# A change to a kernel

A Trainium2 kernel in Tile for eight cores. Each change is traced through the code before it is run; then its result is given, and at the end why.

## The inputs

From the reference program:

~~~python
D_MODEL = 1024
BATCH = 1
SEQ = 256
DEPTH = 1
N_HEADS = 8
HEAD_DIM = 128
ATTN_WIDTH = N_HEADS * HEAD_DIM
CONV_WIDTH = 1024
CONV_K = 3
MOBA_BLOCK = 256
MOBA_TOPK = 3
Q_CHUNK = 8
N_BUCKETS = 32
MAX_DISTANCE = 128
EPS = 1e-6
IN_WIDTHS = (ATTN_WIDTH, ATTN_WIDTH, ATTN_WIDTH, ATTN_WIDTH,
             CONV_WIDTH, CONV_WIDTH, CONV_WIDTH, CONV_WIDTH,
             D_MODEL, D_MODEL)
IN_COLS = sum(IN_WIDTHS)
IN_OFFSETS = tuple(int(o) for o in np.cumsum(IN_WIDTHS)[:-1])
kernel_name = "moba_shortconv_gated_hybrid_layer"
_drawn_inputs = setup_float32
def setup_float32(seed: int = 0) -> dict:
    key = jax.random.key(0)
    ks = jax.random.split(key, 13)
    nrm = jax.random.normal
    f32 = jnp.float32
    return {
        "x": nrm(ks[0], (BATCH, SEQ, D_MODEL), f32),
        "c": nrm(ks[1], (BATCH, D_MODEL), f32),
        "norm_g": 1.0 + 0.05 * nrm(ks[2], (DEPTH, D_MODEL), f32),
        "w_ada": 0.5 * D_MODEL ** -0.5 * nrm(ks[3], (DEPTH, D_MODEL, 3 * D_MODEL), f32),
        "b_ada": 0.1 * nrm(ks[4], (DEPTH, 3 * D_MODEL), f32),
        "w_in": D_MODEL ** -0.5 * nrm(ks[5], (DEPTH, D_MODEL, IN_COLS), f32),
        "conv_w": CONV_K ** -0.5 * nrm(ks[6], (DEPTH, CONV_K, CONV_WIDTH), f32),
        "w_o_attn": ATTN_WIDTH ** -0.5 * nrm(ks[7], (DEPTH, ATTN_WIDTH, D_MODEL), f32),
        "w_o_conv": CONV_WIDTH ** -0.5 * nrm(ks[8], (DEPTH, CONV_WIDTH, D_MODEL), f32),
        "w_out": D_MODEL ** -0.5 * nrm(ks[9], (DEPTH, D_MODEL, D_MODEL), f32),
        "rel_bias": 0.5 * nrm(ks[10], (N_BUCKETS, N_HEADS), f32),
        "final_g": 1.0 + 0.05 * nrm(ks[11], (D_MODEL,), f32),
    }
def setup_float32(seed=0):
    import zlib
    import numpy as np
    out = dict(_drawn_inputs(seed))
    spreads = {}
    factors = {'norm_g': 3.329, 'rel_bias': 4.818}
    for name, (base, spread) in spreads.items():
        noise = np.random.default_rng([zlib.crc32(name.encode()), seed]).standard_normal(out[name].shape)
        drawn = base * np.exp(spread * noise) if base else spread * noise
        out[name] = __import__('jax').numpy.asarray(drawn.astype(out[name].dtype))
    for name, factor in factors.items():
        out[name] = (out[name] * factor).astype(out[name].dtype)
    return out
def setup_inputs():
    return {k: jnp.asarray(v).astype(jnp.bfloat16) for k, v in setup_float32(0).items()}
~~~

## The kernel

This version passes the check below.

~~~python
import math
from contextlib import ExitStack
import ml_dtypes
import numpy as np
from concourse import bass, mybir
BF = mybir.dt.bfloat16
F32 = mybir.dt.float32
ALU = mybir.AluOpType
ACT = mybir.ActivationFunctionType
AX = mybir.AxisListType
MESH = ("core_a", "core_b", "hbm")
PAIR = ("core_a", "core_b")
MASK = -1.0e30
XK = ((0, 2), (2, 4), (4, 8))
CHUNKS = ((0, 64), (64, 64), (128, 64), (192, 64))
def input_shard_spec():
    return {
        "x": (None, MESH, None),
        "c": (None, MESH),
        "w_ada": (None, MESH, None),
        "conv_w": (None, None, PAIR),
        "w_o_attn": (None, PAIR, None),
        "w_o_conv": (None, PAIR, None),
        "w_out": (None, None, MESH),
        "rel_bias": (None, PAIR),
        "final_g": (MESH,),
    }
def _buckets(n):
    n = np.asarray(n)
    nf = np.maximum(n, 1).astype(np.float32)
    large = 16 + (np.log(nf / np.float32(16)) / np.float32(math.log(8.0)) * np.float32(16)).astype(np.int32)
    return np.where(n < 16, n, np.minimum(large, 31))
def _bucket_table():
    t = np.zeros((2, 33, 384), np.float32)
    for j in range(256):
        t[0, int(_buckets(255 - j)), j] = 1.0
    t[0, 32, 256:] = MASK
    t[1, 32, :] = MASK
    t[1, 32, 255] = 0.0
    return t.reshape(66, 384).astype(ml_dtypes.bfloat16)
def _role_table():
    t = np.zeros((2, 128, 4), np.float32)
    t[0, :, 0:3] = (1.0, 0.0, 128 ** -0.5)
    t[1, :, 0:3] = (0.0, 1.0, 1.0)
    return t.reshape(256, 4)
def _after(tc, later, earlier, why):
    tc.add_manual_dep(
        later.ins,
        earlier.ins.name,
        mybir.DependencyInfo(mybir.DependencyClass.Sync, mybir.DependencyReason.DATA),
        reason=why,
    )
def kernel(tc, ins, outs):
    nc = tc.nc
    out = outs[0]
    V, S, G, T, SY = nc.vector, nc.scalar, nc.gpsimd, nc.tensor, nc.sync
    x, c, norm_g, w_ada, b_ada, w_in = (ins[k] for k in ("x", "c", "norm_g", "w_ada", "b_ada", "w_in"))
    conv_w, w_oa, w_oc, w_out = (ins[k] for k in ("conv_w", "w_o_attn", "w_o_conv", "w_out"))
    rel_bias, final_g = ins["rel_bias"], ins["final_g"]
    oh_d = nc.inline_tensor(_bucket_table(), name="oh_tab")
    role_d = nc.inline_tensor(_role_table(), name="role_tab")
    groups = [list(range(8))]
    with (
        tc.sbuf_pool(name="sb", bufs=1) as sb,
        tc.psum_pool(name="ps", bufs=1) as ps,
    ):
        def bank(shape, dt, name):
            return ps.tile(shape, dt, name=name, tag="bank", bufs=8)
        def tile(shape, dt, name):
            return sb.tile(shape, dt, name=name)
        modp = tile([128, 16], F32, "modp")
        mod_all = tile([128, 8, 16], F32, "mod_all")
        gatep = tile([128, 8], F32, "gatep")
        gate_all = tile([128, 8, 8], F32, "gate_all")
        g_own = [tile([128, 2, 128], BF, f"g_own{t}") for t in range(2)]
        yp = [tile([128, 8, 128], BF, f"yp{t}") for t in range(2)]
        y_all = [tile([128, 8, 128], BF, f"y_all{t}") for t in range(2)]
        m_own = [tile([128, n], BF, f"m_own{i}") for i, (_, n) in enumerate(CHUNKS)]
        m_all = [tile([128, 8, 128], BF, f"m_all{t}") for t in range(2)]
        z_own = [tile([128, 64], BF, f"z_own{i}") for i in range(4)]
        z_all = [tile([128, 8, 128], BF, f"z_all{t}") for t in range(2)]
        sq = [tile([128, 2], F32, f"sq{t}") for t in range(2)]
        sq_all = [tile([128, 8, 2], F32, f"sq_all{t}") for t in range(2)]
        xs = [tile([128, 32 * (b - a)], BF, f"xs{i}") for i, (a, b) in enumerate(XK)]
        xa = [tile([128, 8, 32 * (b - a)], BF, f"xa{i}") for i, (a, b) in enumerate(XK)]
        x32 = tile([32, 8, 128], BF, "x32")
        xo = tile([32, 8, 128], BF, "xo")
        shared = [t[:] for t in (mod_all, gate_all, *xa, xo, *y_all, *m_all, *z_all, *sq_all)]
        with tc.manual_schedule():
            S.preload_act_table_set("natural_log_exp_and_others")
            pida = S.partition_id()
            oh = tile([33, 384], BF, "oh")
            S.dma_start(out=oh[:], in_=oh_d[bass.ds((pida & 1) * 33, 33), :])
            warm = tile([128, 512], BF, "warm")
            V.memset(warm[:], 0.0)
            brow = tile([128, 128], BF, "brow")
            V.memset(brow[:], 0.0)
            rel = tile([33, 2], BF, "rel")
            V.memset(rel[:], 1.0)
            ngr = tile([8, 128], BF, "ngr")
            S.dma_start(out=ngr[:], in_=norm_g[0].rearrange("(k p) -> k p", p=128))
            S.dma_start(out=rel[0:32, :], in_=rel_bias[:, :])
            role = tile([128, 4], F32, "role")
            ones = tile([128, 224], BF, "ones")
            V.memset(ones[:], 1.0)
            wada = tile([128, 3072], BF, "wada")
            x16 = tile([128, 256], BF, "x16")
            SY.dma_start(out=x16[:], in_=x[0].rearrange("r (q f) -> (r q) f", q=4))
            for a, b in ((0, 512), (512, 2048)):
                SY.dma_start(out=wada[:, a:b], in_=w_ada[0][:, a:b])
            ccol = tile([128, 1], BF, "ccol")
            G.dma_start(out=ccol[:], in_=c[0].unsqueeze(1))
            G.dma_start(out=brow[0:24, :], in_=b_ada[0].rearrange("(k p) -> k p", p=128))
            stack = ExitStack()
            cc = stack.enter_context(tc.collective(replica_groups=groups, shared_outs=shared, sems=12))
            ident = tile([128, 128], BF, "ident")
            G.affine_select(
                out=ident[:], in_=ones[:, 0:128], pattern=[[-1, 128]], compare_op=ALU.is_equal, fill=0.0,
                base=0, channel_multiplier=1,
            )
            blk = tile([128, 32], F32, "blk")
            G.affine_select(
                out=blk[:], in_=ones[:, 0:32], pattern=[[-4, 32]], compare_op=ALU.is_ge, fill=0.0,
                base=0, channel_multiplier=1,
            )
            G.affine_select(
                out=blk[:], in_=blk[:], pattern=[[4, 32]], compare_op=ALU.is_ge, fill=0.0,
                base=3, channel_multiplier=-1,
            )
            eps = tile([128, 1], F32, "eps")
            V.memset(eps[:], 1e-6)
            def send(i, dst, src):
                cc.remote_dma_broadcast_einops(dst[:], src[:], remote_sem=cc.sems[i], repeat="R p f -> S p R f")
            def recv(i, dst):
                cc.wait_inc(cc.sems[i], 16, acquire=[dst[:]])
            pid = SY.partition_id()
            w_v = w_in[0].rearrange("(k p) n -> p k n", p=128)
            w4 = [tile([128, 8, 256], BF, f"w4_{i}") for i in range(4)]
            def load4(i, ks=slice(0, 8)):
                par = pid & 1
                off = (par * 5120, par * 5120 + 1024, par * 2048 + 2048, par * 4096 + 3072)[i]
                return SY.dma_start(out=w4[i][:, ks, :], in_=w_v[:, ks, bass.ds(off + (pid >> 1) * 256, 256)])
            load4(0)
            junk = tile([128, 512], BF, "junk")
            ms = tile([128, 1], F32, "ms")
            V.tensor_tensor_reduce(
                out=junk[:, 0:256], in0=x16[:], in1=x16[:], scale=1.0 / 1024.0, scalar=0.25e-6,
                op0=ALU.mult, op1=ALU.add, accum_out=ms[:],
            )
            pwarm = bank([128, 512], F32, "pwarm")
            def spin(n, p=pwarm):
                T.matmul(p[:, 0:n], lhsT=warm[:, 0:128], rhs=warm[:, 0:n], start=True, stop=True)
            for _ in range(5):
                spin(512)
            px = bank([128, 2, 128], BF, "px")
            for j in range(2):
                T.transpose(px[:, j, :], x16[:, j * 128 : (j + 1) * 128], ident[:])
            spin(128)
            pss = bank([128, 32], F32, "pss")
            T.matmul(pss[:], lhsT=ms[:].to_broadcast([128, 128]), rhs=blk[:], start=True, stop=True)
            e = tile([128, 1], F32, "e")
            S.activation(e[:], ccol[:], ACT.Exp, scale=-1.0)
            var = tile([128, 32], F32, "var")
            S.activation(var[:], pss[:], ACT.Ln)
            rs = tile([128, 32], F32, "rs")
            S.activation(rs[:], var[:], ACT.Exp, scale=-0.5)
            S.dma_start(out=role[:], in_=role_d[bass.ds((pida & 1) * 128, 128), :])
            S.preload_act_table_set("exp_and_others")
            sc = tile([128, 1], BF, "sc")
            V.tensor_scalar(out=e[:], in0=e[:], scalar1=1.0, scalar2=None, op0=ALU.add)
            V.reciprocal(e[:], e[:])
            V.tensor_tensor(out=sc[:], in0=ccol[:], in1=e[:], op=ALU.mult)
            pm = bank([128, 16], F32, "pm")
            id8 = tile([128, 24], BF, "id8")
            V.tensor_scalar(out=id8[:], in0=ident[:, 0:24], scalar1=0.125, scalar2=None, op0=ALU.mult)
            spin(512)
            def cols(lo, hi):
                for b in range(lo, hi):
                    T.matmul(
                        pm[:, b : b + 1], lhsT=wada[:, b * 128 : (b + 1) * 128], rhs=sc[:], start=(b == 0), stop=False
                    )
            cols(0, 4)
            cols(4, 16)
            T.matmul(pm[:], lhsT=brow[:], rhs=id8[:, 0:16], start=False, stop=True)
            for i, (a, b) in enumerate(XK):
                if i == 2:
                    i_mod = V.tensor_copy(out=modp[:], in_=pm[:])
                q = (b - a) // 2
                V.tensor_tensor(
                    out=xs[i][:].rearrange("p (q c r) -> p q c r", q=q, c=2),
                    in0=px[:].rearrange("p c (r q) -> p q c r", q=4)[:, a // 2 : b // 2],
                    in1=rs[:].unsqueeze(1).unsqueeze(1).to_broadcast([128, q, 2, 32]), op=ALU.mult,
                )
            send(0, mod_all, modp)
            recv(0, mod_all)
            for i in range(3):
                send(8 + i, xa[i], xs[i])
                recv(8 + i, xa[i])
            sel = tile([32, 224], BF, "sel")
            G.affine_select(
                out=sel[:], in_=ones[0:32, :], pattern=[[-1, 224]], compare_op=ALU.is_equal, fill=0.0,
                base=96, channel_multiplier=1,
            )
            u = [tile([128, 258], BF, f"u{h}") for h in range(2)]
            for h in range(2):
                G.memset(u[h][:, 0:2], 0.0)
            png = bank([128, 8], BF, "png")
            spin(512)
            spin(128)
            T.transpose(png[:], ngr[:], ident[0:8, 0:8])
            erow = tile([2, 384], BF, "erow")
            _after(tc, load4(1, slice(0, 2)), i_mod, "keep the first exchanges ahead of the weight stream")
            load4(1, slice(2, 4))
            load4(1, slice(4, 8))
            load4(3, slice(0, 4))
            toep = tile([128, 2, 256], BF, "toep")
            pe2 = bank([2, 384], F32, "pe2")
            T.matmul(pe2[:], lhsT=rel[:], rhs=oh[:], start=True, stop=True)
            S.copy(erow[:], pe2[:])
            for _ in range(3):
                spin(512)
            ng = tile([128, 8], F32, "ng")
            V.tensor_copy(out=ng[:], in_=png[:])
            mods = tile([128, 16], F32, "mods")
            V.tensor_reduce(out=mods[:], in_=mod_all[:].rearrange("p r b -> p b r"), axis=AX.X, op=ALU.add)
            gs = tile([128, 8], F32, "gs")
            V.scalar_tensor_tensor(out=gs[:], in0=mods[:, 8:16], scalar=1.0, in1=ng[:], op0=ALU.add, op1=ALU.mult)
            hT = [tile([128, 256], BF, f"hT{k}") for k in range(8)]
            def modulate(k):
                i = min(k // 2, 2)
                a = (k - XK[i][0]) * 32
                src = xa[i][:, :, a : a + 32]
                dst = hT[k][:].rearrange("p (R r) -> p R r", r=32)
                if k % 4 != 1:
                    V.tensor_scalar(
                        out=dst, in0=src, scalar1=gs[:, k : k + 1], scalar2=mods[:, k : k + 1], op0=ALU.mult, op1=ALU.add
                    )
                else:
                    S.activation(dst, src, ACT.Identity, scale=gs[:, k : k + 1], bias=mods[:, k : k + 1])
            for k in range(8):
                modulate(k)
            pidv = V.partition_id()
            def proj(i, h, p=None, ks=range(8)):
                p = p or bank([128, 256], F32, f"pj{i}{h}")
                for k in ks:
                    T.matmul(
                        p[:], lhsT=w4[i][:, k, h * 128 : (h + 1) * 128], rhs=hT[k][:], start=(k == 0), stop=(k == 7)
                    )
                return p
            qT = [tile([128, 256], BF, f"qT{h}") for h in range(2)]
            kT = [tile([128, 256], BF, f"kT{h}") for h in range(2)]
            yc = tile([128, 2, 256], BF, "yc")
            pq = [bank([128, 256], F32, f"pq{h}") for h in range(2)]
            for k in range(8):
                for h in range(2):
                    proj(0, h, pq[h], (k,))
            for h in range(2):
                er = erow[h : h + 1, :]
                SY.dma_start(
                    out=toep[:, h, :], in_=bass.AP(er.tensor, er.offset + 127, [list(er.ap[0]), [-1, 128], [1, 256]])
                )
            rt = tile([128, 6], BF, "rt")
            SY.dma_start(out=rt[:].rearrange("p (j h) -> p j h", h=2), in_=conv_w[0].rearrange("j (h p) -> p j h", p=128))
            load4(3, slice(4, 8))
            load4(2, slice(0, 4))
            load4(2, slice(4, 8))
            wo = tile([128, 2, 1024], BF, "wo")
            with tc.If((pid & 1) == 0) as cmp:
                SY.dma_start(out=wo[:], in_=w_oa[0].rearrange("(h p) n -> p h n", p=128))
            with cmp.Else():
                SY.dma_start(out=wo[:], in_=w_oc[0].rearrange("(h p) n -> p h n", p=128))
            SY.dma_start(out=wada[:, 2048:3072], in_=w_ada[0][:, 2048:3072])
            SY.dma_start(out=x32[:], in_=x[0].rearrange("r (S f) -> r S f", f=128))
            wm = [tile([128, 8, 128], BF, f"wm{i}") for i in range(2)]
            fg = tile([128, 128], BF, "fg")
            for i in range(2):
                if i == 1:
                    SY.dma_start(out=fg[:], in_=final_g[:].unsqueeze(0).to_broadcast([128, 128]))
                for ks in (slice(0, 8),) if i == 0 else (slice(0, 4), slice(4, 8)):
                    SY.dma_start(out=wm[i][:, ks, :], in_=w_v[:, ks, bass.ds(pid * 128 + 8192 + i * 1024, 128)])
            wout = tile([128, 8, 128], BF, "wout")
            wout_v = w_out[0].rearrange("(k p) n -> p k n", p=128)
            for h in range(2):
                S.activation(qT[h][:], pq[h][:], ACT.Copy, scale=role[:, 2:3])
            taps = tile([128, 6], F32, "taps")
            pk = [bank([128, 256], F32, f"pk{h}") for h in range(2)]
            for k in range(4):
                for h in range(2):
                    proj(1, h, pk[h], (k,))
            for h in range(2):
                p = proj(1, h, pk[h], range(4, 8))
                V.tensor_copy(out=kT[h][:], in_=p[:])
            V.tensor_tensor(out=u[0][:, 2:258], in0=qT[0][:], in1=kT[0][:], op=ALU.mult)
            V.tensor_scalar(out=taps[:], in0=rt[:, 0:6], scalar1=role[:, 1:2], scalar2=None, op0=ALU.mult)
            def first_tap(h):
                G.tensor_scalar(
                    out=yc[:, h, :], in0=u[h][:, 2:258], scalar1=taps[:, 4 + h : 5 + h], scalar2=role[:, 0:1],
                    op0=ALU.mult, op1=ALU.add,
                )
            def tap(j, a, b):
                V.scalar_tensor_tensor(
                    out=yc[:, 0, a:b], in0=u[0][:, j + a : j + b], scalar=taps[:, 2 * j : 2 * j + 1], in1=yc[:, 0, a:b],
                    op0=ALU.mult, op1=ALU.add,
                )
            first_tap(0)
            pgg = bank([128, 2, 256], F32, "pgg")
            pg = [pgg[:, h, :] for h in range(2)]
            def gates(h, ks=range(8)):
                for k in ks:
                    T.matmul(
                        pg[h], lhsT=w4[3][:, k, h * 128 : (h + 1) * 128], rhs=hT[k][:], start=(h + k == 0), stop=(h + k == 8)
                    )
            gates(0, range(0, 4))
            nmax = [tile([128, 1], F32, f"nmax{j}") for j in range(4)]
            ssum = [tile([128, 2], F32, f"ssum{h}") for h in range(2)]
            dp = tile([128, 4, 128], BF, "dp")
            pp = [tile([128, 384], BF, f"pp{h}") for h in range(2)]
            lg = [tile([128, 384], F32, f"lg{h}") for h in range(2)]
            seg = ((0, 128), (128, 384))
            for h in range(2):
                for t in range(2):
                    a, b = seg[t]
                    w = b - a
                    j = 2 * h + t
                    pl = bank([128, 256], F32, f"pl{j}")
                    T.matmul(pl[:, 0:w], lhsT=qT[h][:, t * 128 : (t + 1) * 128], rhs=kT[h][:, 0:w], start=True, stop=True)
                    V.tensor_tensor_reduce(
                        out=lg[h][:, a:b], in0=pl[:, 0:w], in1=toep[:, h, 256 - w : 256], scale=-1.0, scalar=3.0e38,
                        op0=ALU.add, op1=ALU.min, accum_out=nmax[j][:],
                    )
                    if j == 0:
                        V.tensor_tensor(out=u[1][:, 2:258], in0=qT[1][:], in1=kT[1][:], op=ALU.mult)
                    S.activation(
                        pp[h][:, a:b], lg[h][:, a:b], ACT.Exp, scale=-1.0, bias=nmax[j][:], accum_out=ssum[h][:, t : t + 1]
                    )
            gates(1, range(0, 4))
            gates(0, range(4, 8))
            gates(1, range(4, 8))
            cv = [tile([128, 256], F32, f"cv{j}") for j in range(2)]
            def product(j):
                G.tensor_tensor(
                    out=cv[j][:], in0=u[1][:, j : j + 256], in1=taps[:, 2 * j + 1 : 2 * j + 2].to_broadcast([128, 256]),
                    op=ALU.mult,
                )
            product(0)
            first_tap(1)
            product(1)
            G.tensor_tensor(out=yc[:, 1, :], in0=yc[:, 1, :], in1=cv[0][:], op=ALU.add)
            for q in (slice(0, 128), slice(128, 256)):
                G.tensor_tensor(out=yc[:, 1, q], in0=yc[:, 1, q], in1=cv[1][:, q], op=ALU.add)
            tap(1, 0, 256)
            def norm(h):
                V.reciprocal(ssum[h][:], ssum[h][:])
                for t in range(2):
                    V.tensor_scalar(
                        out=dp[:, 2 * h + t, :], in0=ident[:], scalar1=ssum[h][:, t : t + 1], scalar2=None, op0=ALU.mult
                    )
            tg = tile([128, 2, 256], BF, "tg")
            sg = tile([128, 2, 256], BF, "sg")
            norm(0)
            S.activation(tg[:], pgg[:], ACT.Tanh, scale=0.5)
            norm(1)
            def silu(t):
                q = slice(t * 128, (t + 1) * 128)
                V.scalar_tensor_tensor(
                    out=sg[:, :, q], in0=tg[:, :, q], scalar=1.0, in1=pgg[:, :, q], op0=ALU.add, op1=ALU.mult
                )
            def gated_conv(t):
                q = slice(t * 128, (t + 1) * 128)
                V.tensor_tensor(out=sg[:, :, q], in0=sg[:, :, q], in1=yc[:, :, q], op=ALU.mult)
            tap(0, 0, 128)
            silu(0)
            tap(0, 128, 256)
            gated_conv(0)
            vv = [tile([128, 256], BF, f"vv{t}") for t in range(2)]
            pv = [bank([128, 256], F32, f"pv{t}") for t in range(2)]
            def values(t, ks=range(8)):
                for k in ks:
                    T.matmul(
                        pv[t][:], lhsT=hT[k][:, t * 128 : (t + 1) * 128], rhs=w4[2][:, k, :], start=(k == 0), stop=(k == 7)
                    )
                if 7 in ks:
                    S.copy(vv[t][:], pv[t][:])
            pT = [tile([128, 2, 128 * (t + 1)], BF, f"pT{t}") for t in range(2)]
            def weights(t):
                pt = bank([128, 2, 128 * (t + 1)], F32, f"pt{t}")
                for h in range(2):
                    for i in range(t + 1):
                        T.matmul(
                            pt[:, h, i * 128 : (i + 1) * 128], lhsT=pp[h][:, (t + i) * 128 : (t + i + 1) * 128],
                            rhs=dp[:, 2 * h + t, :], start=True, stop=True,
                        )
                S.copy(pT[t][:], pt[:])
            def mix(t):
                p = bank([128, 2, 128], F32, f"pa{t}")
                for h in range(2):
                    for i in range(t + 1):
                        T.matmul(
                            p[:, h, :], lhsT=vv[i][:, h * 128 : (h + 1) * 128], rhs=pT[t][:, h, i * 128 : (i + 1) * 128],
                            start=(i == 0), stop=(i == t),
                        )
                V.tensor_tensor(out=g_own[t][:], in0=p[:], in1=sg[:, :, t * 128 : (t + 1) * 128], op=ALU.mult)
            def project(t):
                for b in range(0, 8, 2):
                    if (t, b) == (0, 4):
                        mix(1)
                    p = bank([128, 2, 128], F32, f"yb{b}{t}")
                    for i in range(2):
                        for h in range(2):
                            T.matmul(
                                p[:, i, :], lhsT=wo[:, h, (b + i) * 128 : (b + i + 1) * 128], rhs=g_own[t][:, h, :],
                                start=(h == 0), stop=(h == 1),
                            )
                    if b % 4 == 0:
                        V.tensor_copy(out=yp[t][:, b : b + 2, :], in_=p[:])
                    else:
                        last = S.copy(yp[t][:, b : b + 2, :], p[:])
                cc.remote_dma_broadcast_einops(
                    y_all[t][:], yp[t][:], remote_sem=cc.sems[2 + t], rearrange="R p S f -> S p R f"
                )
                recv(2 + t, y_all[t])
                return last
            pmm = {}
            tm = [tile([128, 2, 128], BF, f"tm{t}") for t in range(2)]
            def mproj(t, i, ks=range(8)):
                if 0 in ks:
                    pmm[t, i] = bank([128, 128], F32, f"pmm{t}{i}")
                for k in ks:
                    T.matmul(
                        pmm[t, i][:], lhsT=wm[i][:, k, :], rhs=hT[k][:, t * 128 : (t + 1) * 128],
                        start=(k == 0), stop=(k == 7),
                    )
            def gate(t, i):
                return S.activation(tm[t][:, i, :], pmm[t, i][:], ACT.Tanh, scale=0.5)
            values(0)
            weights(0)
            weights(1)
            values(1, range(0, 4))
            mix(0)
            silu(1)
            gated_conv(1)
            values(1, range(4, 8))
            pgt = bank([128, 8], F32, "pgt")
            for b in range(8):
                o = 2048 + b * 128
                T.matmul(pgt[:, b : b + 1], lhsT=wada[:, o : o + 128], rhs=sc[:], start=(b == 0), stop=False)
            T.matmul(pgt[:], lhsT=brow[:], rhs=id8[:, 16:24], start=False, stop=True)
            i_gate = V.tensor_scalar(out=gatep[:], in0=pgt[:], scalar1=0.25, scalar2=None, op0=ALU.mult)
            cc.remote_dma_broadcast_einops(xo[:], x32[:], remote_sem=cc.sems[1], rearrange="R p S f -> S p R f")
            send(1, gate_all, gatep)
            cc.wait_inc(cc.sems[1], 32, acquire=[gate_all[:], xo[:]])
            def load_out(a, b, earlier):
                _after(tc, SY.dma_start(out=wout[:, a:b, :], in_=wout_v[:, a:b, :]), earlier, "let an exchange go ahead")
            load_out(0, 1, i_gate)
            load_out(1, 3, project(0))
            mproj(0, 0, range(0, 2))
            i_y1 = project(1)
            load_out(3, 5, i_y1)
            load_out(5, 8, i_y1)
            gcol = tile([128, 1], BF, "gcol")
            with nc.allow_low_precision("column operand of a matmul"):
                V.tensor_reduce(
                    out=gcol[:], in_=gate_all[:].rearrange("p r b -> p b r")[:, bass.ds(pidv, 1), :], axis=AX.X, op=ALU.add
                )
            mproj(0, 0, range(2, 8))
            gate(0, 0)
            mproj(0, 1)
            gate(0, 1)
            wog = tile([128, 8, 128], BF, "wog")
            ys = tile([128, 4, 128], BF, "ys")
            ysum = tile([128, 2, 128], BF, "ysum")
            def gated(a, b):
                V.tensor_tensor(
                    out=wog[:, a:b, :], in0=wout[:, a:b, :], in1=gb[:].unsqueeze(1).to_broadcast([128, b - a, 128]),
                    op=ALU.mult,
                )
            mms = [tile([128, 2, n], BF, f"mm{i}") for i, (_, n) in enumerate(CHUNKS)]
            halves = (slice(0, 64), slice(64, 128))
            def merge(c):
                lo, n = CHUNKS[c]
                q = slice(lo % 128, lo % 128 + n)
                py = bank([128, 2, n], F32, f"py{c}")
                for o in range(2):
                    for j in range(4):
                        T.matmul(
                            py[:, o, :], lhsT=ident[:], rhs=y_all[1][:, 2 * j + o, q], start=(j == 0), stop=(j == 3)
                        )
                V.scalar_tensor_tensor(
                    out=mms[c][:], in0=tm[1][:, :, q], scalar=1.0, in1=py[:], op0=ALU.add, op1=ALU.mult
                )
            def merged(c):
                lo, n = CHUNKS[c]
                t, q = lo // 128, slice(lo % 128, lo % 128 + n)
                V.tensor_tensor(out=m_own[c][:], in0=mms[c][:, 0, :], in1=mms[c][:, 1, :], op=ALU.add)
                cc.remote_dma_broadcast_einops(
                    m_all[t][:, :, q], m_own[c][:], remote_sem=cc.sems[4 + t], repeat="R p f -> S p R f"
                )
            for q in halves:
                V.tensor_tensor(out=ys[:, :, q], in0=y_all[0][:, 0:4, q], in1=y_all[0][:, 4:8, q], op=ALU.add)
            for q in halves:
                V.tensor_tensor(out=ysum[:, :, q], in0=ys[:, 0:2, q], in1=ys[:, 2:4, q], op=ALU.add)
            for c, q in enumerate(halves):
                V.scalar_tensor_tensor(
                    out=mms[c][:], in0=tm[0][:, :, q], scalar=1.0, in1=ysum[:, :, q], op0=ALU.add, op1=ALU.mult
                )
            mproj(1, 0)
            gate(1, 0)
            pgb = bank([128, 128], F32, "pgb")
            T.matmul(pgb[:], lhsT=gcol[:].to_broadcast([128, 128]), rhs=ident[:], start=True, stop=True)
            gb = tile([128, 128], BF, "gb")
            S.copy(gb[:], pgb[:])
            merged(0)
            merged(1)
            gated(0, 3)
            cc.wait_inc(cc.sems[4], 32, acquire=[m_all[0][:]])
            mproj(1, 1)
            i_tm = gate(1, 1)
            merge(2)
            merge(3)
            _after(tc, S.preload_act_table_set("natural_log_exp_and_others"), i_tm, "table for the final norm")
            merged(2)
            merged(3)
            gated(3, 5)
            gated(5, 8)
            cc.wait_inc(cc.sems[5], 32, acquire=[m_all[1][:]])
            ZC = ((0, 0, 64), (0, 64, 64), (1, 0, 64), (1, 64, 64))
            pz = [bank([128, n], F32, f"pz{c}") for c, (_, _, n) in enumerate(ZC)]
            for c, (t, o, n) in enumerate(ZC):
                for i in range(4):
                    T.matmul(
                        pz[c][:], lhsT=sel[:, 96 - 32 * i : 224 - 32 * i], rhs=xo[:, 4 * t + i, o : o + n],
                        start=(i == 0), stop=False,
                    )
            pw = bank([128, 512], F32, "pw")
            spin(512, pw)
            def share(c):
                t, o, n = ZC[c]
                cc.remote_dma_broadcast_einops(
                    z_all[t][:, :, o : o + n], z_own[c][:], remote_sem=cc.sems[6 + t], repeat="R p f -> S p R f"
                )
            for c, (t, o, n) in enumerate(ZC):
                p = pz[c]
                for k in range(8):
                    T.matmul(p[:], lhsT=m_all[t][:, k, :], rhs=wog[:, k, o : o + n], start=False, stop=(k == 7))
                V.tensor_tensor(out=z_own[c][:], in0=p[:], in1=fg[:, o : o + n], op=ALU.mult)
                i = o // 64
                if c < 3:
                    share(c)
                S.activation(junk[:, 0:n], p[:], ACT.Square, scale=1.0 / 32.0, accum_out=sq[t][:, i : i + 1])
                if c == 1:
                    send(6, sq_all[0], sq[0])
                    cc.wait_inc(cc.sems[6], 48, acquire=[z_all[0][:], sq_all[0][:]])
            send(11, sq_all[1], sq[1])
            share(3)
            recv(11, sq_all[1])
            cc.wait_inc(cc.sems[7], 32, acquire=[z_all[1][:]])
            out_v = out[0].rearrange("(t p) (r f) -> p t r f", p=128, f=128)
            fs = [tile([128, 1], F32, f"fs{t}") for t in range(2)]
            ob = [tile([128, 8, 128], BF, f"ob{t}") for t in range(2)]
            def total(t):
                every = sq_all[t][:].rearrange("p r i -> p (r i)")
                if t == 0:
                    V.tensor_reduce(out=fs[t][:], in_=every, axis=AX.X, op=ALU.add)
                else:
                    S.activation(junk[:, 0:16], every, ACT.Identity, accum_out=fs[t][:])
                S.activation(fs[t][:], fs[t][:], ACT.Ln, bias=eps[:])
                S.activation(fs[t][:], fs[t][:], ACT.Exp, scale=-0.5)
            total(0)
            total(1)
            def scale(t, a, b):
                V.tensor_scalar(out=ob[t][:, a:b], in0=z_all[t][:, a:b], scalar1=fs[t][:], scalar2=None, op0=ALU.mult)
            for i in range(2):
                rs_ = slice(4 * i, 4 * i + 4)
                scale(0, rs_.start, rs_.stop)
                SY.dma_start(out=out_v[:, 0, rs_], in_=ob[0][:, rs_])
            scale(1, 0, 6)
            S.activation(ob[1][:, 6:8], z_all[1][:, 6:8], ACT.Copy, scale=fs[1][:])
            SY.dma_start(out=out_v[:, 1], in_=ob[1][:])
            stack.close()
~~~

## The check

Each version is built for the chip and then run in the instruction-level simulator with its race detector on. The run must end, and the outputs must be finite and agree with the reference within bounds. A version can fail by a data race, a semaphore race, a deadlock, NaN or inf, wrong values, a read of memory that it has not written, or a refusal by the build. The simulator fills memory that was never written with NaN and refuses most reads of bytes that still belong to an earlier tile. Tile gives a tile its slot at its first write; tiles of one tag take their slots in the order in which the code first writes them, while other ready work may be reordered; a deadlock over slots is found when the kernel is built. The race detector takes semaphore waits and drains, with what follows from them, as order. Queue order serves between TensorE's matmuls and transposes, except in the row-tile case below; on another engine it does not order a compute instruction's write after an earlier compute instruction's read, whatever the distance. It also counts as data races, when nothing orders them, two engines on one PSUM bank and 32-partition quadrant, reads included; two matmuls from different row tiles of one tiling mode into one bank and quadrant; and two Pool instructions in which different Q7 cores both read or both write the same 16 partitions, the cores being counted from each operand's start partition. A wait on an engine's compute instruction covers its earlier compute instructions. Most reads of SBUF or PSUM bytes last written under another tensor's name are refused, padding included.

## Change 1, to the kernel above

~~~diff
--- before.py
+++ after.py
@@ -112,7 +112,7 @@
             G.dma_start(out=ccol[:], in_=c[0].unsqueeze(1))
             G.dma_start(out=brow[0:24, :], in_=b_ada[0].rearrange("(k p) -> k p", p=128))
             stack = ExitStack()
-            cc = stack.enter_context(tc.collective(replica_groups=groups, shared_outs=shared, sems=12))
+            cc = stack.enter_context(tc.collective(replica_groups=groups, shared_outs=shared, sems=13))
             ident = tile([128, 128], BF, "ident")
             G.affine_select(
                 out=ident[:], in_=ones[:, 0:128], pattern=[[-1, 128]], compare_op=ALU.is_equal, fill=0.0,
@@ -544,16 +544,19 @@
                     T.matmul(p[:], lhsT=m_all[t][:, k, :], rhs=wog[:, k, o : o + n], start=False, stop=(k == 7))
                 V.tensor_tensor(out=z_own[c][:], in0=p[:], in1=fg[:, o : o + n], op=ALU.mult)
                 i = o // 64
-                if c < 3:
+                total_sq = sq[t][:, i : i + 1]
+                if i == 0:
                     share(c)
-                S.activation(junk[:, 0:n], p[:], ACT.Square, scale=1.0 / 32.0, accum_out=sq[t][:, i : i + 1])
-                if c == 1:
-                    send(6, sq_all[0], sq[0])
-                    cc.wait_inc(cc.sems[6], 48, acquire=[z_all[0][:], sq_all[0][:]])
-            send(11, sq_all[1], sq[1])
-            share(3)
-            recv(11, sq_all[1])
-            cc.wait_inc(cc.sems[7], 32, acquire=[z_all[1][:]])
+                    S.activation(junk[:, 0:n], p[:], ACT.Square, scale=1.0 / 32.0, accum_out=total_sq)
+                else:
+                    V.tensor_tensor_reduce(
+                        out=junk[:, 256 : 256 + n], in0=p[:], in1=p[:], scale=1.0 / 1024.0, scalar=0.0,
+                        op0=ALU.mult, op1=ALU.add, accum_out=total_sq,
+                    )
+                    send(11 + t, sq_all[t], sq[t])
+                    share(c)
+                    recv(11 + t, sq_all[t])
+                    cc.wait_inc(cc.sems[6 + t], 32, acquire=[z_all[t][:]])
             out_v = out[0].rearrange("(t p) (r f) -> p t r f", p=128, f=128)
             fs = [tile([128, 1], F32, f"fs{t}") for t in range(2)]
             ob = [tile([128, 8, 128], BF, f"ob{t}") for t in range(2)]
~~~

### Trace

1. The diff, hunk by hunk.
- Hunk 1: `sems=12` becomes `sems=13`, so `cc.sems[12]` exists.
- Hunk 2: the test `c < 3` becomes `i == 0`. The ScalarE `Square` stays for `i == 0` only. For `i == 1` a new `V.tensor_tensor_reduce` reads `p[:]` (PSUM tile `pz[c]`, tag "bank", [128, 64] fp32) as both `in0` and `in1`, writes `junk[:, 256:320]` and `sq[t][:, 1:2]`. The `sq_all[t]` exchange moves to `cc.sems[11 + t]`. The `z_all[t]` wait becomes 32 on `cc.sems[6 + t]`. The four lines after the loop move into it.

2. Semaphore indices. `send(11 + t, ...)` gives 11 for t = 0 and 12 for t = 1. With `sems=13` the valid indices are 0 to 12. Other users: 0 (`mod_all`), 1 (`xo`, `gate_all`), 2 and 3 (`y_all`), 4 and 5 (`m_all`), 6 and 7 (`z_all`), 8 to 10 (`xa`). Neither 11 nor 12 collides with these.

3. The loop by hand. `ZC = ((0, 0, 64), (0, 64, 64), (1, 0, 64), (1, 64, 64))` and `i = o // 64`.
- c = 0: t = 0, i = 0. `share(0)` into `z_all[0][:, :, 0:64]` on sem 6; ScalarE writes `sq[0][:, 0:1]`.
- c = 1: t = 0, i = 1. VectorE writes `sq[0][:, 1:2]`; `send(11, ...)`, `share(1)` on sem 6, `recv(11, ...)`, wait 32 on sem 6.
- c = 2: t = 1, i = 0. `share(2)` on sem 7; ScalarE writes `sq[1][:, 0:1]`.
- c = 3: t = 1, i = 1. VectorE writes `sq[1][:, 1:2]`; `send(12, ...)`, `share(3)` on sem 7, `recv(12, ...)`, wait 32 on sem 7.

4. Do the counts match? `recv` is `cc.wait_inc(cc.sems[i], 16, ...)` for one broadcast, so each broadcast counts 16. Sem 6 receives `share(0)` and `share(1)`: 32, equal to the wait. The old constant 48 was 2 × 16 for the shares plus 16 for `send(6, sq_all[0], sq[0])`; that send has left sem 6, and 48 − 16 = 32. Sem 7 receives `share(2)` and `share(3)`: 32. Sems 11 and 12 receive one send each and wait 16. Every wait asks for the full total that its semaphore ever gets, so no partial set of increments can meet it.

5. Do the removed waits leave a reader uncovered? Removed: the 48 wait acquiring `z_all[0]` and `sq_all[0]`, `recv(11, sq_all[1])`, and the 32 wait on sem 7. Replaced by `recv(11, sq_all[0])`, the sem 6 wait acquiring `z_all[0]`, `recv(12, sq_all[1])` and the sem 7 wait acquiring `z_all[1]`. The readers `total(t)`, `scale(t, a, b)` and the `ACT.Copy` from `z_all[1]` come after the loop. All four buffers keep an acquire, and all are in `shared`.

6. Can the waits form a cycle? At c = 1 both waits follow this core's own `send(11, ...)`, `share(0)` and `share(1)` in the code; at c = 3 likewise. Every core runs the same lines, and each send depends only on `pz[c]`, `fg` and `sq`, which need nothing from sems 6, 7, 11 or 12. No slot is added: the "bank" tiles are unchanged. The waits can be met.

7. Is `sq[t]` whole before its send? `send(11 + t, sq_all[t], sq[t])` reads [128, 2]. Column 0 is written at c = 0 or 2 by ScalarE, column 1 at c = 1 or 3 by VectorE, both under the name `sq{t}` and both earlier in the code than the send. The section is Tile code outside any `tile_critical`, so the read follows both writers by tile dependency. Each column is fp32 at offset 0 or 4 bytes, aligned.

8. `junk`. The tile is `tile([128, 512], BF, "junk")`; columns 256:320 lie inside it. ScalarE writes 0:64 and later 0:16; the first reduce wrote 0:256. The new range overlaps none of these. The two new reduces (c = 1, c = 3) both write 256:320 on VectorE, a write after write that Tile tracks on the tile. Nothing reads `junk`.

9. Neighbours on VectorE and the bank. Before the new reduce stands `V.tensor_tensor(out=z_own[c][:], in0=p[:], in1=fg[:, o : o + n], ...)`: the same engine reads the same bank, so no second engine is on `pz[1]` or `pz[3]` after the last matmul with `stop=(k == 7)`. For c = 0 and 2 ScalarE and VectorE both read `pz[c]`; Tile serializes two engines on one bank of a tensor. The new instruction has no SBUF tensor input, so the quadrant hang condition, which needs two SBUF inputs, is not met.

10. Intended value. ScalarE computed (p/32)² = p²/1024 summed over 64 columns. The new form intends p·p × `scale=1.0 / 1024.0` with seed `scalar=0.0`, summed by `op1=ALU.add`. The first reduce uses this form on `x16` for a mean of squares. On paper the two agree.

11. Are the operands legal? The line is `in0=p[:], in1=p[:]` with `p = pz[c]` and `pz = [bank([128, n], F32, ...)]`, where `bank` is `ps.tile(...)` from `tc.psum_pool`. Both tensor inputs of one VectorE instruction are in PSUM. The Trainium skill, "PSUM — Partial Sum Buffer", states that a VectorE instruction may take at most one tensor input from PSUM, and that given two the chip reads the second as zeros without an error. Its exceptions are pointer scalars and the MATCH pairs. `in1` here is a [128, 64] tensor stream, so neither exception applies. That both inputs name the same tile does not change the count of PSUM tensor inputs. The two existing reduces differ: one has both inputs in SBUF (`x16`, `x16`), the other one PSUM and one SBUF input (`pl`, `toep`). The new instruction breaks the rule, at c = 1 and again at c = 3.

12. What follows if the instruction were let through? With `in1` read as zeros, `sq[t][:, 1]` = 0. `total(t)` then sums 8 of the 16 partial terms, about half the mean square. `fs` = exp(−0.5 · ln(half + 1e-6)) is about √2 too large, and every output is about 41 % off, finite. That would be wrong values.

13. Weighing. Semaphores, acquires, slots, `sq` and `junk` all close in steps 2 to 9. The one fault is the double PSUM input of step 11, present on every schedule and visible from static operands alone. The builder's own check is not printed, and the Trainium skill does not say which stage rejects this form. An operand pair that the hardware rules forbid is most likely met at the build, which precedes simulation. The second possibility is the wrong values of step 12; a small one is a simulator that reads both inputs correctly and passes. The forecast is a refusal by the build at the new `V.tensor_tensor_reduce` for c = 1.

Verdict before the run: the build refuses it (chance of passing: 7 in 100).

### Result

The version was refused by the build.

~~~text
AssertionError: custom_op TENSOR_TENSOR_REDUCE: in0 and in1 are both PSUM; copy one to SBUF first
~~~

## Trying a fix

Step 11 found this fault: in `TENSOR_TENSOR_REDUCE`, `in0` and `in1` are both `p[:]`, the PSUM tile `pz[c]`, at c = 1 and c = 3. The repair has to supply one operand from SBUF while the sum stays on VectorE.

~~~diff
--- before.py
+++ after.py
@@ -550,6 +550,8 @@
                     S.activation(junk[:, 0:n], p[:], ACT.Square, scale=1.0 / 32.0, accum_out=total_sq)
                 else:
+                    zf = tile([128, n], F32, f"zf{t}")
+                    V.tensor_copy(out=zf[:], in_=p[:])
                     V.tensor_tensor_reduce(
-                        out=junk[:, 256 : 256 + n], in0=p[:], in1=p[:], scale=1.0 / 1024.0, scalar=0.0,
+                        out=junk[:, 256 : 256 + n], in0=p[:], in1=zf[:], scale=1.0 / 1024.0, scalar=0.0,
                         op0=ALU.mult, op1=ALU.add, accum_out=total_sq,
                     )
~~~

The fp32 copy gives `in1` an SBUF operand with the same values, so the product is still p squared and the reduce has one PSUM input, as in the `pl` and `toep` reduce. The two new tiles take 256 bytes per partition each, and Tile orders copy before reduce. The remaining risks are SBUF space and something in the moved exchanges or the thirteenth semaphore that the refusal hid; counts of 16 and 32 match, so both look small. Chance of passing: 90 in 100.

The patched version passed the check.

The patched version passed, so the build accepts one PSUM input with one SBUF input, and the moved exchanges, their counts and the thirteenth semaphore hold in the simulator; it was not run on a chip. The patch cures the fault and keeps the sum on VectorE. It costs one more VectorE instruction at each odd chunk and two small tiles. The run tested these parts only together.

## Why change 1 failed

The deciding rule is that a VectorE instruction takes at most one tensor input from PSUM. It comes from the Trainium skill, "PSUM — Partial Sum Buffer", and the build enforces it for this instruction. Before the change these lines were protected because each chunk used `S.activation(junk[:, 0:n], p[:], ACT.Square, ...)`, which has a single tensor input.

On a chip. The build refuses this version, so no program exists and nothing reaches a chip.

The trace in hindsight. Step 11 decided it, by tracing `p` to the PSUM pool and counting two tensor inputs. The waits of step 6 hold no engine: `cc.wait_inc` executes nothing by default. Later accesses of the acquired buffers wait, here `total(t)`, `scale` and the `ACT.Copy` from `z_all[1]`, and no send depends on those. Step 13 rested on an unprinted builder check; the message settles that the build rejects this form. Steps 2 to 8 could not be tested on the refused version, but the patched version keeps those exchanges and its run showed no second fault. The wrong values of step 12 were never run.

To carry over. When a VectorE instruction takes two tensor inputs, follow both back to their pools and count those in PSUM: at most one may be. The same PSUM tile given twice counts as two, while a pointer scalar does not count.
